# A change to a kernel

A Trainium2 kernel in raw Bass. Each change is traced through the code before it is run; then its result is given, and at the end why.

## The inputs

From the reference program:

~~~python
D_MODEL = 1024
BATCH = 1
SEQ = 256
DEPTH = 2
DEC_BATCH = 8
DEC_SEQ = 1
PAST_LEN = 2048
PAGE_SIZE = 128
N_EVEN = (DEPTH + 1) // 2
N_ODD = DEPTH // 2
GLA_HEADS = 4
GLA_DV = D_MODEL // 2 // GLA_HEADS
GLA_DK = GLA_DV // 2
GLA_KW = GLA_HEADS * GLA_DK
GLA_VW = GLA_HEADS * GLA_DV
GLA_GATE_RANK = 16
GLA_TAU = 16.0
GLA_CHUNK = 16
CONV_CH = D_MODEL // 2
CONV_WIDTH = 31
IN0_SIZES = (GLA_KW, GLA_KW, GLA_VW, GLA_VW, GLA_GATE_RANK, 2 * CONV_CH)
IN0_WIDTH = sum(IN0_SIZES)
MIX0_WIDTH = GLA_VW + CONV_CH
POOL_WINDOWS = (2, 4, 8, 16)
POOL_GROUPS = len(POOL_WINDOWS)
POOL_GC = D_MODEL // POOL_GROUPS
POOL_BUF = max(POOL_WINDOWS) - 1
MOE_GROUPS = 4
MOE_EXPERTS = 4
MOE_TOPK = 2
MOE_FF = 512
ALPHA = (2 * DEPTH) ** 0.25
BETA = (8 * DEPTH) ** -0.25
LN_EPS = 1e-5
kernel_name = "hybrid_gla_conformer_pool_hmoe_step"
~~~

The reference program's inputs, by name, type and shape:

~~~text
x_prompt: float32 [1, 256, 1024]
x_sample: float32 [8, 1, 1024]
state_gla: float32 [1, 8, 4, 64, 128]
state_conv: float32 [1, 8, 30, 512]
state_pool: float32 [1, 8, 15, 1024]
c_prompt: float32 [1, 1024]
c_sample: float32 [8, 1024]
w_ada: float32 [2, 2, 1024, 3072]
b_ada: float32 [2, 2, 3072]
ln_g: float32 [2, 2, 1024]
ln_b: float32 [2, 2, 1024]
w_in_even: float32 [1, 1024, 2576]
w_a2: float32 [1, 16, 256]
b_a: float32 [1, 256]
gla_norm_g: float32 [1, 512]
conv_w: float32 [1, 31, 512]
conv_b: float32 [1, 512]
conv_ln_g: float32 [1, 512]
conv_ln_b: float32 [1, 512]
w_out_even: float32 [1, 1024, 1024]
w_grp_pool: float32 [1, 4, 256, 256]
pool_scale: float32 [1, 1024]
w_out_odd: float32 [1, 1024, 1024]
w_coarse: float32 [2, 1024, 4]
b_coarse: float32 [2, 4]
w_fine: float32 [2, 4, 1024, 4]
b_fine: float32 [2, 4, 4]
w_gate: float32 [2, 4, 4, 1024, 512]
w_up: float32 [2, 4, 4, 1024, 512]
w_down: float32 [2, 4, 4, 512, 1024]
~~~

## The kernel

This version passes the check below. Parts that the changes do not touch are left out, as marked.

~~~python
from contextlib import ExitStack
import numpy as np
import concourse.bass as bass
from concourse import mybir
F32 = mybir.dt.float32
I32 = mybir.dt.int32
BF16 = mybir.dt.bfloat16
ALU = mybir.AluOpType
ACT = mybir.ActivationFunctionType
AX_X = mybir.AxisListType.X
P = 128
D = 1024
KD = D // P
SEQ = 256
NS = 8
T = SEQ + NS
TT = 3
HEADS, DK, DV = 4, 64, 128
TAPS = 31
HIST = TAPS - 1
CC = 4
PBUF = 15
WINDOWS = (2, 4, 8, 16)
EXPERTS = 16
FF = 512
KF = FF // P
C = 32
MAXCH = EXPERTS + (2 * T) // C + 1
STEPS = (T + C - 1) // C
ALPHA = (2 * 2) ** 0.25
EPS = 1e-5
TAU = 16.0
LEVELS = 7
RAMP = 16
NONE = 8192.0
FAR = 1e30
ADA_UNITS, ADA_FRONT = 6, 4
PIECES = [(0, 0, 4), (0, 4, 6), (1, 0, 4), (1, 4, 6), (2, 0, 3), (2, 3, 4), (2, 4, 6), (3, 0, 4), (3, 4, 6)]
V_LNG, V_LNB, V_BA, V_GN, V_CB, V_CLG, V_CLB, V_PS, V_CW = 96, 128, 160, 162, 166, 170, 174, 178, 186
V_ALL = V_CW + TAPS * CC
K_ID, K_ONE, K_TRI = 0, 128, 256
K_MASK = 384
K_SELB = K_MASK + LEVELS * 128
K_TOKENS = K_SELB + NS * DK
K_SLOT = K_TOKENS + SEQ + 4 * NS
K_BASE = K_SLOT + C
K_NCH = K_BASE + MAXCH + 2
K_TOK = K_NCH + STEPS
K_RCNT = K_TOK + TT
K_SELP = K_RCNT + 4 * RAMP
K_SELC = K_SELP + 4 * NS
K_VALID = K_SELC + 2 * NS
K_DESC = K_VALID + TT
K_HEAD = K_DESC + 4
K_NONE = K_HEAD + 7
K_FOLD = K_NONE + EXPERTS
K_ALL = K_FOLD + 20
NSLOT = 10
RING = 6
LATE0 = 3200
HOMES = [[4, 5, 0, 6, 7, 8, 1, 2, 3, 9], [6, 7, 8, 1, 5, 0, 3, 9, 4, 2]]
# ... lines 62 to 75 left out
PLAN = load_plan()
SLOT = dict(PLAN)
FILL = {n: [s for m, s in PLAN[:i + 1] if len(m) == 2].count(SLOT[n]) for i, (n, _) in enumerate(PLAN)}
ORDER = [n for n, _ in PLAN]
def last_held(name):
    return [n for n in ORDER[:ORDER.index(name)] if SLOT[n] == SLOT[name]][-1:]
# ... lines 82 to 120 left out
    def __init__(self, eng, sem):
        self.eng, self.sem, self.value, self.done = eng, sem, {}, []
    def __call__(self, ins, signal=None):
        s = self.sem if signal is None else signal
        ins.then_inc(s, 1)
        self.value[s.name] = self.value.get(s.name, 0) + 1
        self.done.append((s, self.value[s.name]))
        return ins
    def sync(self, back=0):
        if len(self.done) > back:
            self.eng.wait_ge(*self.done[-1 - back])
def build(nc, I, O):
    with ExitStack() as ctx:
        def sb(name, shape, dt=F32):
            return ctx.enter_context(nc.sbuf_tensor(name, shape, dt))
        def sem(name):
            return ctx.enter_context(nc.semaphore(name))
        BIG = 9152 + 128 + 3 * KD * T
# ... lines 139 to 161 left out
        used = [0]
        def part(cols, restart=None):
            if restart is not None:
                used[0] = restart
            a = used[0]
            used[0] += cols
            assert used[0] <= 9152, used[0]
            return work[:, a:a + cols]
# ... lines 170 to 194 left out
        TAPPED = len(tapped)
        SHARED = [(c, j) for c in (1, 3) for j in range(TAPS)] + [(2, j) for j in range(TAPS - 4, TAPS)]
        NSHARED = len(SHARED)
# ... lines 198 to 203 left out
        PW = 16 + SEQ
# ... lines 205 to 210 left out
        silu = part(P, 0)
        hid = part(P)
        hidt = part(P)
        ysb = part(2 * P)
# ... lines 215 to 217 left out
        both = part(2 * TT * C).rearrange("p (i t c) -> p i t c", i=2, t=TT)
        pk = part(TT * C).rearrange("p (t c) -> p t c", t=TT)
        NCH = MAXCH + 1
# ... lines 221 to 243 left out
        tabs = part(2 * NCH)
# ... lines 245 to 255 left out
        banks = ctx.enter_context(nc.psum_tensor("bank", [P, 8, 512], F32))
        bank = [banks[:, i, :] for i in range(8)]
        ASIDE = (12, 13, 14, 22, 23)
        def ada_bank(i):
            if i in ASIDE:
                return bank[7][:, 2 * P:]
            return bank[7 if i < 2 * ADA_UNITS else 3]
        def ada_rows_bank(i):
            return bank[6 if i <= 2 * ADA_UNITS or i == 22 else 2]
        fold = cT[:, 9 * KD:9 * KD + 18].rearrange("p (h w) -> p h w", h=2)
        GFIN, ROUTE = bank[0][:, 0:2 * DV], bank[6][:, 256:512]
        RANKS = bank[0][:, 0:64]
        POOLED = bank[6][:, 0:KD * NS]
        LN_SUM, LN_VAR = [bank[i][:, 0:T] for i in (4, 0, 0, 0)], [bank[i][:, 0:T] for i in (5, 1, 1, 1)]
        GU, TABS = bank[0][:, 0:2 * P], bank[6][:, 2 * P:3 * P]
        GATH, Y = bank[1][:, 0:2 * P], bank[7][:, 0:2 * P]
        SUM = [bank[2 + i // 2][:, SEQ * (i % 2):SEQ * (i % 2 + 1)] for i in range(KD)]
        SAMPLES, SAMPLES_T = bank[6][:, 0:DK], bank[6][:, P:2 * P]
        MEAN_PART, VAR_PART = ([bank[i][:, 0:T] for i in n] for n in ((5, 0, 1, 0), (0, 4, 4, 4)))
        LOGITS, LOGITS_S = [bank[i][:, 0:SEQ] for i in (0, 4)], [bank[i][:, 0:NS] for i in (1, 5)]
        TURNED = 2 * TT + 1
        ACT_TILES = 6
        GROUPS = (3, 0, 1, 2)
        GROUP_TILES = [2 * g + c for g in GROUPS for c in range(2)]
# ... lines 280 to 286 left out
        FINAL_AFFINE = {n: I[n].rearrange("l s d -> (l s) d")[3:4, :] for n in ("ln_g", "ln_b")}
        XT = [banks[:, 0:2, :], banks[:, 2:4, :], banks[0:NS, 6:8, :]]
# ... lines 289 to 299 left out
        def E(name):
            if name not in ev:
                ev[name] = sem(name)
            return ev[name]
        def unit_free(eng, name):
            for n in last_held(name):
                if n[0] == "ada":
                    eng.wait_ge(E("ada_units"), n[1] + 1)
                elif n[0] == "in":
                    eng.wait_ge(E("z_done"), Z_TILES.index((n[1], 3)) + 1)
                else:
                    eng.wait_ge(E(n[0] + "_done"), 4 * (n[1] + 1))
        def unit_ready(pe, name):
            pe.wait_ge(unit_in[SLOT[name]], 16 * FILL[name])
        def held(s):
            return ring[:, s, :] if s < RING else late[:, s - RING, :] if s < NSLOT - 1 else spare
        def at(s):
            return 4096 * (s + 1) if s < RING else 4096 * (RING + 1) + LATE0 + 4096 * (s - RING) if s < NSLOT - 1 else 0
        def gate_first(l, e):
            return at(SLOT[(l, e, 0)]) < at(SLOT[(l, e, 1)])
        def gate_and_up(l, e):
            a, b = sorted(at(SLOT[(l, e, i)]) for i in range(2))
            whole = arena[:, :]
            return bass.AP(whole.tensor, whole.offset + a, [whole.ap[0], (b - a, 2), (1, 4096)])
        def expert_fills(l, e, n):
            per_layer = len(range(e % n, EXPERTS, n))
            return 16 * (l * per_layer + e // n + 1)
        def slot(name, m):
            return held(SLOT[name]).rearrange("p (k n) -> p k n", k=m)
        def bcast(ap, shape):
            return ap.broadcast_to(shape)
        w_in = I["w_in_even"][0]
        zcols = {"q": 0, "k": 256, "v": 512, "g": 1024, "alr": 1536, "ua": 1552, "ug": 2064}
        def ksplit(ap):
            return ap.rearrange("(k p) n -> p k n", p=P)
        def ada_slice(i):
            s, n = divmod(i, ADA_UNITS)
            return ksplit(I["w_ada"][s // 2, s % 2][:, FF * n:FF * (n + 1)])
        def unit_source(name):
            kind, n = name
            if kind == "ada":
                return ada_slice(n)
            if kind == "in":
                a = zcols["q" if n == "qk" else n]
                return ksplit(w_in[:, a:a + FF])
            return ksplit(I["w_out_even" if kind == "out0" else "w_out_odd"][0][:, FF * n:FF * (n + 1)])
        ONCE = {n: sem(n) for n in ("table_ready", "bounds_ready", "hots_ready", "tabs_done", "tabs_copied",
                                 "samples_copied", "samples_turned")}
        M = [{**ONCE, **{n: sem(f"{n}{l}") for n in (
            "pick_half", "picked", "gathered", "chunk_ready", "gu_half", "gu_done", "silu_done", "hid_done", "hid_turned", "down_done", "y_copied", "scat_ready", "scattered")}} for l in range(2)]
        LN_BASE = [0, KD, 2 * KD + 1, 3 * KD + 1]
        VEC_ROWS = []
# ... lines 352 to 358 left out
        N_ROWS, N_SMALL, N_ROUTE = len(VEC_ROWS), 2, 14
        def ln_gain(idx, k):
            return vec[:, V_LNG + KD * idx + k:V_LNG + KD * idx + k + 1]
        def ln_bias(idx, k):
            return vec[:, V_LNB + KD * idx + k:V_LNB + KD * idx + k + 1]
        Z_UNITS = ("qk", "ug", "ua", "v", "g")
        Z_TILES = ([("alr", 0), ("qk", 0), ("la", 0), ("la", 1)] + [("qk", n) for n in range(1, 4)]
                   + [(nm, n) for n in range(4) for nm in ("ug", "ua")] + [(nm, n) for nm in ("v", "g") for n in range(4)])
        Z_BANK = [0, 1, 2, 3, 4, 5, 0] + [4 + i % 2 for i in range(16)]
        Z_BY = ["d" if nm in ("la", "ua") else "a" for nm, _ in Z_TILES]
        Z_COUNT = {w: Z_BY.count(w) for w in "ad"}
        def h_ready(eng, idx, k):
            if k < ACT_TILES:
                eng.wait_ge(E("ln_h"), ACT_TILES * idx + k + 1)
            else:
                eng.wait_ge(E("ln_h_last"), (KD - ACT_TILES) * idx + k - ACT_TILES + 1)
        def z_free(eng, i):
            eng.wait_ge(E("z_copied_" + Z_BY[i]), Z_BY[:i + 1].count(Z_BY[i]))
        def tap(j, c):
            return vec[:, V_CW + j * CC + c:V_CW + j * CC + c + 1]
        ATTENTION = ("v_tr0", "v_tr1", "vs_tr", "hist_done", "o_done", "kl_tr", "conv_rows_tr", "gfin_done", "os_done")
        def attended(name):
            return E("attention_step"), ATTENTION.index(name) + 1
        block = ctx.enter_context(nc.Block())
        @block.sync
        def _(sp):
            sp.dma_start(cs[0:1, 0, :], I["c_prompt"]).then_inc(s_c, 16)
            sp.dma_start(cs[1:9, 0, :], I["c_sample"]).then_inc(s_c, 16)
            sp.dma_start(con[:, 0:K_MASK], I["shape_constants"][:, 0:K_MASK]).then_inc(s_con, 16)
            def fill(name):
                sp.dma_start(slot(name, KD), unit_source(name)).then_inc(unit_in[SLOT[name]], 16)
            def expert_unit(l, i, e):
                name = ("w_gate", "w_up", "w_down")[i if i == 2 or gate_first(l, e) else 1 - i]
                w = I[name][l, e % 4, e // 4]
                return w.rearrange("(k p) n -> p k n" if i == 2 else "(p k) n -> p k n", p=P)
            def fill_expert(l, e, i):
                if i == 0:
                    sp.dma_start(slot((l, e, i), KD), expert_unit(l, i, e)).then_inc(first_in[e % 4], 16)
                elif i == 1:
                    for half in range(2):
                        fill_half(l, e, half)
                else:
                    sp.dma_start(slot((l, e, i), KF), expert_unit(l, i, e)).then_inc(down_in[e % 4], 16)
            def fill_half(l, e, half):
                ks = slice(KD // 2 * half, KD // 2 * (half + 1))
                sp.dma_start(slot((l, e, 1), KD)[:, ks, :], expert_unit(l, 1, e)[:, ks, :])\
                    .then_inc((second_in, second_in2)[half][e % 3], 16)
            def through(l, e):
                return sp.value_load(tab[l][0:1, e + 1:e + 2], min_val=1, max_val=MAXCH)
            def fill_rest(l):
                sp.wait_ge(M[l]["table_ready"], l + 1)
                for e in range(3, EXPERTS):
                    chunks = through(l, e - 3)
                    for half in range(2):
                        sp.wait_ge(M[l][("gu_half", "gu_done")[half]], chunks)
                        fill_half(l, e, half)
                    fill_expert(l, e, 2)
                    sp.wait_ge(M[l]["down_done"], chunks)
                    if e < EXPERTS - 1:
                        fill_expert(l, e + 1, 0)
# ... lines 419 to 505 left out
        def _(pe):
            mm, tr = nc.tensor.matmul, nc.tensor.transpose
            pending = []
            def keep_warm(n, b):
                for _ in range(n):
                    mm(bank[b][:, 0:2 * P], ident, con[:, 0:2 * P], start=True, stop=True)
            def ada_unit(i, columns=True):
                if i == 0:
                    pe.wait_ge(E("cT_ready"), 1)
                if i >= 1:
                    pe.wait_ge(E("ada_rows_copied"), i)
                unit_ready(pe, ("ada", i))
                w = slot(("ada", i), KD)
                for k in range(KD):
                    for hf in range(2):
                        r = 64 * (k % 2) + 32 * hf
                        last = mm(ada_rows_bank(i)[r:r + 32, 0:2 * P], cT[:, 9 * k:9 * k + 32], w[:, k, 2 * P * hf:2 * P * (hf + 1)],
                                  start=(k < 2), stop=(k >= KD - 2), tile_position=(0, r))
                last.then_inc(E("ada_units"), 1)
                if columns:
                    ada_columns()
                pending.append(i)
# ... lines 528 to 540 left out
            def column_sums(name, src, dst):
                n = len(src)
                for i in range(n):
                    last = mm(dst, ones, src[i], start=(i == 0), stop=(i == n - 1))
                last.then_inc(E(name), 1)
            def partial_sums(dst, src, tiles, first):
                for q, m in enumerate(tiles):
                    last = mm(dst[C * q:C * (q + 1), :], ones[:, 0:C], src[:, m, :], start=first is not False, stop=not first,
                              tile_position=(0, C * q))
                return last
            def spread_sum(n, dst, name):
                pe.wait_ge(E("ln_part_copied"), n)
                mm(dst, ones, ln_part[:, :], start=True, stop=True).then_inc(E(name), 1)
            def layer_norm_sum(idx, half):
                pe.wait_ge(E("ln_r"), LN_BASE[idx] + 4 * half + 4)
                last = partial_sums(MEAN_PART[idx], t1, range(4 * half, 4 * half + 4), not half)
                if half:
                    last.then_inc(E("ln_part_done"), 1)
            def layer_norm_sum_x(idx):
                keep_warm(3, 7)
                for half in range(2):
                    pe.wait_ge(E("ln_r"), LN_BASE[idx] + 4 * half + 5)
                    last = partial_sums(MEAN_PART[idx], x, range(4 * half, 4 * half + 4), not half)
                last.then_inc(E("ln_part_done"), 1)
            def layer_norm_mean(idx):
                spread_sum(2 * idx + 1, LN_SUM[idx], "ln_sum")
            def layer_norm_var(idx):
                for half in range(2):
                    pe.wait_ge(E("ln_sq"), 4 * idx + 2 * half + 2)
                    last = partial_sums(VAR_PART[idx], t2, range(4 * half, 4 * half + 4), not half)
                last.then_inc(E("ln_part_done"), 1)
            def layer_norm_spread(idx):
                spread_sum(2 * idx + 2, LN_VAR[idx], "ln_var")
            def token_major(use, src):
                for t in range(TT):
                    n = min(P, T - t * P)
                    for hf in range(2):
                        b = bank[2 * t + hf]
                        for m in range(4):
                            last = tr(b[0:n, P * m:P * (m + 1)], src[:, 4 * hf + m, t * P:t * P + n], ident)
                        last.then_inc(E("tm_tr"), 1)
            def token_major_out():
                def turn_x(t, k):
                    n = min(P, T - t * P)
                    return tr(XT[t][:, k // 4, P * (k % 4):P * (k % 4 + 1)], x[:, k, t * P:t * P + n], ident)
# ... lines 586 to 599 left out
                def part(dst, k, tokens):
                    q = C * (k % 4)
                    return mm(dst[q:q + 20, :], wr[:, l, k, :], h[:, k, tokens], start=(k < 4), stop=(k >= 4),
                              tile_position=(0, q))
# ... lines 604 to 619 left out
            def ranks(l):
                pe.wait_ge(E("route_mask"), l + 1)
                pe.wait_ge(E("tm_a"), TURNED * l + 1)
                flat = mask4.rearrange("p t n -> p (t n)")
                mm(RANKS, tri, flat, start=True, stop=False)
                mm(RANKS[:, 2 * EXPERTS:3 * EXPERTS], ident, con[:, K_NONE:K_NONE + EXPERTS], start=False, stop=False)
                mm(RANKS[:, 3 * EXPERTS:], ones[0:NS, :], flat[0:NS, 2 * EXPERTS:3 * EXPERTS], start=False, stop=False)
                mm(RANKS[:, EXPERTS:3 * EXPERTS], ones, flat[:, 0:2 * EXPERTS], start=False, stop=False)
                for t in range(2, TT + 1):
                    last = mm(RANKS[:, EXPERTS * t:], ones, flat[:, 0:EXPERTS * (TT + 1 - t)], start=False, stop=(t == TT))
                last.then_inc(E("route_ranks"), 1)
            def moe(l):
                m = M[l]
                def gather(n):
                    pe.wait_ge(m["picked"], n)
                    for t in range(TT):
                        for q in range(4):
                            last = mm(GATH[C * q:C * (q + 1), :].rearrange("p (k i) -> p k i", k=KD), pk[:, t, :],
                                      htm[:, t, :].rearrange("p (k q i) -> p q k i", k=KD, q=4)[:, q],
                                      start=(t == 0), stop=(t == TT - 1), tile_position=(0, C * q))
                    last.then_inc(m["gathered"], 1)
                def tables():
                    pe.wait_ge(m["hots_ready"], l + 1)
                    for n in range(2 * TT):
                        i, t = divmod(n, TT)
                        for q in range(4):
                            last = mm(TABS[C * q:C * (q + 1), 0:2 * NCH], hot_r[:, i, t, :],
                                      hot_c[:, i, t].rearrange("p b c -> p (b c)"), start=(n == 0),
                                      stop=(n == 2 * TT - 1), tile_position=(0, C * q))
                    last.then_inc(m["tabs_done"], 1)
                def gate_up(wgu, ks):
                    for k in ks:
                        for q in range(4):
                            cols = wgu[:, :, FF * k:FF * (k + 1)].rearrange("p a (j q i) -> p q a j i", j=KF, q=4)[:, q]
                            last = mm(GU[C * q:C * (q + 1), :].rearrange("p (a j i) -> p a j i", a=2, j=KF),
                                      hgc[:, C * k:C * (k + 1)], cols, start=(k == 0), stop=(k == KD - 1),
                                      tile_position=(0, C * q))
                    return last
                def down(wd):
                    for q in range(4):
                        for dq in range(4):
                            last = mm(Y[C * dq:C * (dq + 1), :], hidt[:, C * q:C * (q + 1)],
                                      wd[:, q, 2 * P * dq:2 * P * (dq + 1)], start=(q == 0), stop=(q == 3),
                                      tile_position=(0, C * dq))
                    last.then_inc(m["down_done"], 1)
                def rows_ready(n):
                    pe.wait_ge(m["scat_ready"], n)
                    pe.wait_ge(m["y_copied"], n)
                def sample_sums(final=False):
                    for q in range(4):
                        last = mm(SAMPLES[C * q:C * (q + 1), :], sct[:, SEQ:], ysb[:, DK * q:DK * (q + 1)], start=False, stop=final,
                                  tile_position=(0, C * q), skip_group_check=True)
                    return last
                def scatter(final=False):
                    for b in range(2):
                        for dq in range(4):
                            r = slice(C * dq, C * (dq + 1))
                            last = mm(SUM[2 * dq + b], ysb[r, P * b:P * (b + 1)], sct[r, 0:SEQ], start=False, stop=final and b == 1,
                                      tile_position=(C * dq, 0), skip_group_check=True)
                    return last
                pe.wait_ge(E("tm_a"), TURNED * l + 2 * TT)
                pe.wait_ge(E("logits_zeroed"), l + 1)
                pe.wait_ge(m["table_ready"], l + 1)
                pe.wait_ge(m["bounds_ready"], l + 1)
                def bounds_of(e0):
                    n = min(3, EXPERTS - e0)
                    word = pe.value_load(bounds[l][0:1, e0 // 3:e0 // 3 + 1], min_val=0, max_val=2 ** 24 - 1)
                    return [pe.snap(((word >> (6 * i)) & 63).with_bounds(min_val=0, max_val=MAXCH)) for i in range(n + 1)]
                first_bounds = bounds_of(0)
                gather(1)
                tables()
                pe.wait_ge(E("tm_a"), TURNED * (l + 1))
                for n in ("y_copied", "scat_ready"):
                    pe.sem_inc(m[n], 1)
                def expert(e, lo, hi):
                    wgu, wd = gate_and_up(l, e), slot((l, e, 2), KF)
                    with pe.Fori(lo, hi) as g:
                        g1, g2 = pe.snap(g + 1), pe.snap(g + 2)
                        pe.wait_ge(m["chunk_ready"], g1)
                        pe.wait_ge(first_in[e % 4], expert_fills(l, e, 4))
                        pe.wait_ge(second_in[e % 3], expert_fills(l, e, 3))
                        gate_up(wgu, range(KD // 2)).then_inc(m["gu_half"], 1)
                        pe.wait_ge(second_in2[e % 3], expert_fills(l, e, 3))
                        gate_up(wgu, range(KD // 2, KD)).then_inc(m["gu_done"], 1)
                        rows_ready(g1)
                        gather(g2)
                        scatter()
                        sample_sums().then_inc(m["scattered"], 1)
                        pe.wait_ge(m["hid_turned"], g1)
                        pe.wait_ge(E("ada_copied"), (5, 9)[l])
                        pe.wait_ge(down_in[e % 4], expert_fills(l, e, 4))
                        down(wd)
# ... lines 712 to 769 left out
            def level(s):
# ... lines 771 to 776 left out
                for hd in range(HEADS):
                    o, r = bank[2 * (s % 2) + hd % 2], slice(DK * (hd % 2), DK * (hd % 2 + 1))
                    for tt in range(n):
                        tq = tt if s <= LEVELS else 1
# ... lines 781 to 810 left out
            def spread_v(i):
                if i >= 2:
                    pe.wait_ge(E("vb_taken"), i - 1)
                for bb in range(2):
                    b = 2 * i + bb
                    for r in range(2):
                        last = mm(bank[2 + i % 2][DK * r:DK * (r + 1), SEQ * bb:SEQ * (bb + 1)].rearrange(
                                      "p (a n) -> p a n", a=2),
                                  con[0:NS, K_SELB + DK * b:K_SELB + DK * (b + 1)], vs4[:, r], start=True, stop=True)
                last.then_inc(E("vb_done"), 1)
            spread_v(0)
            spread_v(1)
            pe.wait_ge(E("level_copied"), LEVELS + 2)
            for hd in range(HEADS):
                o = bank[hd // 2][:, SEQ * (hd % 2):SEQ * (hd % 2 + 1)]
                mm(o.rearrange("p (b t) -> p b t", b=2), vtm[:, 0, P * hd:P * (hd + 1)], att[:, hd, 0:3:2, :],
                   start=True, stop=False)
                last = mm(o[:, P:SEQ], vtm[:, 1, P * hd:P * (hd + 1)], att[:, hd, 1, :], start=False, stop=True)
            last.then_inc(E("attention_step"), 1)
            pe.wait_ge(E("kl_ready"), 1)
# ... lines 831 to 842 left out
            for hd in range(HEADS):
                r = slice(DK * (hd % 2), DK * (hd % 2 + 1))
                for tt in range(2):
                    last = mm(GFIN[r, DV * (hd // 2):DV * (hd // 2 + 1)], kltm[:, 2 * (hd // 2) + tt, r],
                              vtm[:, tt, P * hd:P * (hd + 1)], start=(tt == 0), stop=(tt == 1))
            last.then_inc(E("attention_step"), 1)
            pe.wait_ge(E("o_copied"), 2)
            for i in range(2):
                last = mm(bank[(1, 7)[i]][:, :], ones, t1[:, 2 * i:2 * i + 2, 0:SEQ], start=True, stop=True)
            ada_unit(4)
            pe.wait_ge(E("state_new"), 1)
            for a in range(2):
                for b in range(NS):
                    for hd in (2 * a, 2 * a + 1):
                        r = slice(DK * (hd % 2), DK * (hd % 2 + 1))
                        last = mm(bank[2 + hd % 2][:, NS * a + b:NS * a + b + 1], state[r, b, DV * a:DV * (a + 1)],
                                  q_[r, a, SEQ + b:SEQ + b + 1], start=True, stop=True)
            last.then_inc(E("attention_step"), 1)
            pe.wait_ge(E("os_copied"), 2)
            mm(bank[5][:, 0:HEADS * NS], ones, t1[:, 0:4, SEQ:T], start=True, stop=True).then_inc(E("norm_sums"), 1)
            pe.wait_ge(E("cn_r"), 1)
            pe.wait_ge(E("tap_added"), NSHARED)
            partial_sums(bank[3][:, 0:T], t1[:, CC:], range(CC), None).then_inc(E("norm_sums"), 1)
            pe.wait_ge(E("cn_part_copied"), 1)
            mm(bank[3][:, 0:T], ones, ln_part[:, :], start=True, stop=True).then_inc(E("norm_sums"), 1)
            ada_unit(5, False)
            pe.wait_ge(E("norm_sq"), 1)
            partial_sums(bank[0][:, 0:T], t2, range(HEADS), None).then_inc(E("norm_sums"), 1)
            pe.wait_ge(E("norm_sq"), 3)
            partial_sums(bank[4][:, 0:T], t2[:, CC:], range(CC), None).then_inc(E("norm_sums"), 1)
            ada_columns()
            pe.wait_ge(E("cn_part_copied"), 2)
            mm(bank[4][:, 0:T], ones, ln_part[:, :], start=True, stop=True).then_inc(E("norm_sums"), 1)
            ada_columns()
            ada_unit(6)
# ... lines 878 to 881 left out
            last.then_inc(E("on_spread"), 1)
            def projection(name, idx, src, b0, src_ready, order, units):
                for m in range(KD):
                    if m >= 4:
# ... lines 886 to 895 left out
                    if m == 5:
                        layer_norm_sum(idx, 0)
                    if m in units:
                        ada_unit(units[m])
                layer_norm_sum(idx, 1)
            projection("out0", 0, acc, 0, lambda i: (E("cn_silu"), i + 1) if i < CC else (E("out0_src"), i - CC + 1),
                       (4, 5, 6, 7, 0, 1, 2, 3), {1: 7, 3: 8})
            layer_norm_mean(0)
# ... lines 904 to 913 left out
            pe.wait_ge(E("logits_taken"), 1)
            ada_unit(12, False)
            ranks(0)
            pe.wait_ge(E("tm_a"), 3)
            ada_unit(13)
            ada_unit(14)
# ... lines 920 to 955 left out
            pe.wait_ge(E("grp_copied"), 5)
            projection("out1", 2, t2, 4, lambda i: (E("grp_copied"), i + 1), GROUP_TILES, {3: 18, 5: 19})
            layer_norm_mean(2)
            ada_unit(20)
# ... lines 960 to 970 left out
            ranks(1)
            pe.wait_ge(E("tm_a"), TURNED + 3)
            ada_unit(23)
            ada_columns()
# ... lines 975 to 977 left out
        def _(act):
            fn = nc.scalar.activation
            A = Steps(act, act_n)
            def copy(dst, src, signal=None, scale=1.0):
                return A(fn(dst, src, ACT.Copy, scale=scale), signal)
            def ada_unit(i):
                act.wait_ge(E("ada_units"), i + 1)
                if i >= 2:
                    act.wait_ge(E("ada_tr"), i - 1)
                copy(ada_rows[:, i % 2, :], ada_rows_bank(i)[:, 0:2 * P], E("ada_rows_copied"))
# ... lines 988 to 1000 left out
            def z_tile(i):
# ... lines 1002 to 1006 left out
                elif name == "qk" and n < 2:
                    copy(q_[:, n, :], b[:, 0:T], E("z_copied_a"), scale=DK ** -0.5)
                elif name == "qk":
                    copy(k_[:, n - 2, :], b[:, 0:T], E("z_copied_a"))
# ... lines 1011 to 1018 left out
            def level_exp(s):
                act.wait_ge(E("level_diff"), s)
                A(fn(dE[:, 2 * SEQ * (s % 2):2 * SEQ * (s % 2 + 1)], dE[:, 2 * SEQ * (s % 2):2 * SEQ * (s % 2 + 1)],
                     ACT.Exp), E("level_exp"))
# ... lines 1023 to 1069 left out
                copy(t1[:, 2 * i:2 * i + 2, 0:SEQ], bank[i][:, :].rearrange("p (a t) -> p a t", a=2), E("o_copied"))
            act.wait_ge(*attended("kl_tr"))
            copy(kltm, bank[7][:, :].rearrange("p (a n) -> p a n", a=4), E("kl_copied"))
            taps(55, NSHARED)
            act.wait_ge(*attended("conv_rows_tr"))
            copy(conv_rows[0:HIST + NS, :], bank[5][0:HIST + NS, :], E("conv_rows_copied"))
            act.wait_ge(*attended("gfin_done"))
            copy(gfin, GFIN.rearrange("p (a n) -> p a n", a=2), E("gfin_copied"))
            ada_unit(4)
            act.wait_ge(*attended("os_done"))
            for r in range(2):
                copy(t1[:, r:4:2, SEQ:T], bank[2 + r][:, 0:2 * NS].rearrange("p (a t) -> p a t", a=2), E("os_copied"))
            warmed = iter(range(8))
            def warm_up(func):
                i = next(warmed)
                A(fn(warm[:, i:i + 1], epsb[:, :], func))
            warm_up(ACT.Sqrt)
            act.wait_ge(E("norm_sums"), 2)
            copy(ln_part[:, :], bank[3][:, 0:T], E("cn_part_copied"))
            act.wait_ge(E("norm_c"), 1)
            A(fn(t2[:, 0:4, :], t1[:, 0:4, :], ACT.Square), E("norm_sq"))
            for p in range(2):
                act.wait_ge(E("norm_c"), p + 2)
                c = slice(4 + 2 * p, 6 + 2 * p)
                A(fn(t2[:, c, :], t1[:, c, :], ACT.Square), E("norm_sq"))
            act.wait_ge(E("norm_sums"), 4)
            A(fn(rstd4, bank[0][:, 0:T], ACT.Sqrt, scale=1.0 / DV, bias=epsb[:, 0:1]), E("norm_std"))
            act.wait_ge(E("norm_sums"), 5)
            copy(ln_part[:, :], bank[4][:, 0:T], E("cn_part_copied"))
            ada_unit(5)
            act.wait_ge(E("norm_sums"), 6)
            A(fn(stat[:, :], bank[4][:, 0:T], ACT.Sqrt, scale=1.0 / (C * FF), bias=epsb[:, 0:1]), E("norm_std"))
            warm_up(ACT.Silu)
            for c in range(CC):
                act.wait_ge(E("cn_hat"), c // 2 + 1)
                A(fn(acc[:, 4 + c, :], t1[:, 4 + c, :], ACT.Silu, scale=vec[:, V_CLG + c:V_CLG + c + 1],
                     bias=vec[:, V_CLB + c:V_CLB + c + 1]), E("cn_silu"))
            for i in range(6, 9):
                ada_unit(i)
            def layer_norm(idx, units=()):
                s = idx + 1
                act.wait_ge(E("ln_part_done"), 2 * idx + 1)
                copy(ln_part[:, :], MEAN_PART[idx], E("ln_part_copied"))
                for p in range(4):
                    act.wait_ge(E("ln_c"), 4 * idx + p + 1)
                    A(fn(t2[:, 2 * p:2 * p + 2, :], t1[:, 2 * p:2 * p + 2, :], ACT.Square), E("ln_sq"))
                for i in units[:1]:
                    ada_unit(i)
                act.wait_ge(E("ln_part_done"), 2 * idx + 2)
                copy(ln_part[:, :], VAR_PART[idx], E("ln_part_copied"))
                act.wait_ge(E("ln_var"), idx + 1)
                A(fn(stat[:, :], LN_VAR[idx], ACT.Sqrt, scale=1.0 / (C * D), bias=epsb[:, 0:1]), E("ln_std"))
                for i in units[1:]:
                    ada_unit(i)
                act.wait_ge(E("modulation"), idx + 1)
                for m in range(ACT_TILES):
                    act.wait_ge(E("ln_n"), 4 * idx + m // 2 + 1)
                    A(fn(h[:, m, 0:SEQ], t1[:, m, 0:SEQ], ACT.Identity, scale=ada[:, s, KD + m, 0:1],
                         bias=ada[:, s, m, 0:1]), E("ln_h"))
                if idx == 1:
                    act.wait_ge(E("ln_n"), 4 * idx + 4)
                    ada_unit(16)
                    for i, m in enumerate(GROUP_TILES):
                        A(fn(x[:, m, :], t1[:, m, :], ACT.Identity, scale=ln_scaled[:, 0, KD + m:KD + m + 1],
                             bias=ln_scaled[:, 1, KD + m:KD + m + 1]), E("x_copied"))
                        if i == 3:
                            ada_unit(17)
            def token_major(use, dst, t):
                n = min(P, T - t * P)
                for hf in range(2):
                    act.wait_ge(E("tm_tr"), 2 * TT * use + 2 * t + hf + 1)
                    copy(dst[0:n, t, :].rearrange("p (k m i) -> p m k i", k=KD, m=KD)[:, 4 * hf:4 * (hf + 1)],
                         bank[2 * t + hf][0:n, :].rearrange("p (m i k) -> p m k i", m=4, k=KD), E("tm_a"))
            def routing_logits(l):
                act.wait_ge(E("logits_zeroed"), l + 1)
                act.wait_ge(E("route_logits"), 3 * l + 2)
                A(fn(lgt[:, 0:SEQ], LOGITS[l], ACT.Identity, bias=br[:, l:l + 1]), E("route_lg"))
            def routing_exp(l, i):
                act.wait_ge(E("route_d"), 2 * l + i)
                A(fn(small[5 * i - 4], small[5 * i - 5], ACT.Exp), E("route_e"))
            def moe(l):
                m = M[l]
                act.wait_ge(m["table_ready"], l + 1)
                total = act.value_load(tab[l][0:1, EXPERTS:EXPERTS + 1], min_val=EXPERTS, max_val=MAXCH)
                with act.Fori(0, total) as g:
                    g1 = act.snap(g + 1)
                    act.wait_ge(m["gu_done"], g1)
                    fn(silu, GU[:, 0:P], ACT.Silu).then_inc(m["silu_done"], 1)
                    act.wait_ge(m["down_done"], g1)
                    act.wait_ge(m["scattered"], g1)
                    fn(ysb, Y, ACT.Copy).then_inc(m["y_copied"], 1)
            def route(l, units):
                routing_logits(l)
                token_major(l, htm, 0)
                routing_exp(l, 1)
                token_major(l, htm, 1)
                routing_exp(l, 2)
                if l:
                    act.wait_ge(E("mix0_stored"), 2)
                token_major(l, htm, 2)
                nothing = lambda n: ysb.unsqueeze(1).broadcast_to([P, n, 2 * P])
                act.wait_ge(E("tm_a"), TURNED * l + 2 * TT)
                A(fn(banks[:, 3:6, :].rearrange("p b (a n) -> p (b a) n", a=2), nothing(6), ACT.Copy))
                for i in units:
                    ada_unit(i)
                A.sync()
                A(fn(bank[2].rearrange("p (a n) -> p a n", a=2), nothing(2), ACT.Copy))
                act.wait_ge(M[l]["tabs_copied"], l + 1)
                A(fn(SAMPLES, ysb[:, 0:DK], ACT.Copy), E("tm_a"))
            warm_up(ACT.Sqrt)
            layer_norm(0, (9, 10))
            ada_unit(11)
            route(0, (12, 13, 14))
            moe(0)
            warm_up(ACT.Sqrt)
            layer_norm(1, (15,))
            act.wait_ge(E("pool_rows_tr"), 1)
            for i in range(2):
# ... lines 1188 to 1205 left out
        def _(dve):
            v = nc.vector
            S = Steps(dve, dve_n)
            def tt(out, a, b, op, signal=None):
                return S(v.tensor_tensor(out, a, b, op), signal)
            def ts(out, a, s1, s2, op0, op1, signal=None):
                return S(v.tensor_scalar(out, a, s1, s2, op0, op1), signal)
            def stt(out, a, s, b, op0, op1, signal=None):
                return S(v.scalar_tensor_tensor(out=out, in0=a, scalar=s, in1=b, op0=op0, op1=op1), signal)
            def one_op(out, a, s1, op, signal=None):
                return S(v.tensor_scalar(out, a, s1, None, op), signal)
# ... lines 1217 to 1249 left out
            def fold_norm(s):
                g, b = (ln_scaled[:, i, KD * (s - 1):KD * s].unsqueeze(2).broadcast_to([P, KD, 9]) for i in range(2))
                shift, scale, spare = (ada[:, s, KD * i:KD * (i + 1), :] for i in range(3))
                S.sync()
                tt(spare, scale, b, ALU.mult)
                tt(scale, scale, g, ALU.mult)
                S.sync()
                tt(shift, shift, spare, ALU.add, E("modulation"))
            def modulate0():
                S.sync()
                tt(h[:, :, SEQ:T], x[:, :, SEQ:T], ada[:, 0, KD:2 * KD, 1:9], ALU.mult)
                S.sync()
                tt(h[:, :, SEQ:T], h[:, :, SEQ:T], ada[:, 0, 0:KD, 1:9], ALU.add)
                for k in range(KD):
                    ts(h[:, k, 0:SEQ], x[:, k, 0:SEQ], ada[:, 0, KD + k, 0:1], ada[:, 0, k, 0:1], ALU.mult, ALU.add,
                       E("h0_ready"))
            def projected(name, s, b0):
                S.sync()
                for m in range(KD):
                    dve.wait_ge(E(name + "_done"), m + 1)
                    src = bank[b0 + m % 4][:, 0:T]
                    tt(stat[:, NS * m:NS * (m + 1)], src[:, SEQ:T], ada[:, s, 2 * KD + m, 1:9], ALU.mult)
                    stt(t1[:, m, 0:SEQ], src[:, 0:SEQ], ada[:, s, 2 * KD + m, 0:1], x[:, m, 0:SEQ], ALU.mult, ALU.add,
                        E(name + "_taken"))
                    S.sync(1)
                    tt(t1[:, m, SEQ:T], stat[:, NS * m:NS * (m + 1)], x[:, m, SEQ:T], ALU.add, E("ln_r"))
            def clear_chunk(l):
                S(v.memset(lgt[:, T:], 0.0))
                S(v.memset(mask4[:, TT, :], 0.0))
                S(v.memset(ysb, 0.0))
                S(v.memset(tabf, 0.0))
                S(v.memset(sct, 0.0), E("logits_zeroed"))
            def layer_norm(idx):
                dve.wait_ge(E("ln_sum"), idx + 1)
                for p in range(4):
                    stt(t1[:, 2 * p:2 * p + 2, :], LN_SUM[idx].unsqueeze(1).broadcast_to([P, 2, T]), -1.0 / (C * D),
                        (t1, x)[idx % 2][:, 2 * p:2 * p + 2, :], ALU.mult, ALU.add, E("ln_c"))
                def modulation():
                    ada_copy(idx + 1, 3 if idx == 1 else 0)
                    fold_norm(idx + 1)
                if idx < 2:
                    modulation()
                dve.wait_ge(E("ln_std"), idx + 1)
                S(v.reciprocal(stat[:, :], stat[:, :]))
                S.sync()
                for p in range(4):
                    if idx == 2 and p == 2:
                        modulation()
                    tt(t1[:, 2 * p:2 * p + 2, :], t1[:, 2 * p:2 * p + 2, :],
                       stat[:, :].unsqueeze(1).broadcast_to([P, 2, T]), ALU.mult, E("ln_n"))
                s = idx + 1
                S.sync()
                tt(h[:, :, SEQ:T], t1[:, :, SEQ:T], ada[:, s, KD:2 * KD, 1:9], ALU.mult)
                S.sync()
                tt(h[:, :, SEQ:T], h[:, :, SEQ:T], ada[:, s, 0:KD, 1:9], ALU.add, E("h_samples"))
                for k in range(ACT_TILES, KD):
                    ts(h[:, k, 0:SEQ], t1[:, k, 0:SEQ], ada[:, s, KD + k, 0:1], ada[:, s, k, 0:1], ALU.mult, ALU.add,
                       E("ln_h_last"))
                if idx != 1:
                    scale_x(idx, 0)
            def scale_x(idx, k0):
                for k in range(k0, k0 + 2):
                    ts(x[:, k, :], t1[:, k, :], ln_scaled[:, 0, KD * idx + k:KD * idx + k + 1],
                       ln_scaled[:, 1, KD * idx + k:KD * idx + k + 1], ALU.mult, ALU.add)
# ... lines 1314 to 1333 left out
            def gated(n):
                i = Z_TILES.index(("ua", n))
                dve.wait_ge(E("z_done"), i + 1)
                dve.wait_ge(E("z_copied_a"), Z_BY[:i].count("a"))
                tt(glu[:, n, HIST:HIST + T], bank[Z_BANK[i]][:, 0:T], sg[:, n, :], ALU.mult, E("z_copied_d"))
            def level_diff(s):
                b2 = 2 ** (s - 1)
                S.sync()
                view = lambda ap: ap.rearrange("p (m s j) -> p m s j", s=2, j=b2)
                bb, dd = view(bcum), view(dE[:, 2 * SEQ * (s % 2):2 * SEQ * (s % 2 + 1)])
                m = SEQ // b2
                ref = bb[:, :, 0, b2 - 1:b2].broadcast_to([P, m, b2])
                tt(dd[:, :, 1, :], bb[:, :, 1, :], ref, ALU.subtract)
                tt(dd[:, :, 0, :], ref, bb[:, :, 0, :], ALU.subtract, E("level_diff"))
            def level_qk(s):
                dve.wait_ge(E("level_exp"), s)
                if s >= 3:
                    dve.wait_ge(E("level_done"), s - 1)
                ex = dE[:, 2 * SEQ * (s % 2):2 * SEQ * (s % 2 + 1)].rearrange("p (a t) -> p a t", a=2)
                c = slice(SEQ * (s % 2), SEQ * (s % 2 + 1))
                tt(qt[:, :, c], q_[:, :, 0:SEQ], ex, ALU.mult)
                tt(kt[:, :, c], k_[:, :, 0:SEQ], ex, ALU.mult, E("level_qk"))
# ... lines 1356 to 1377 left out
            def taps(i0, i1):
                for c, j in tap_order[i0:i1]:
                    if j == 0:
                        ts(t1[:, 4 + c, 0:SEQ], glu[:, c, 0:SEQ], tap(0, c), vec[:, V_CB + c:V_CB + c + 1],
                           ALU.mult, ALU.add)
                    else:
                        dve.wait_ge(*newest[c])
                        stt(t1[:, 4 + c, 0:SEQ], glu[:, c, j:j + SEQ], tap(j, c), t1[:, 4 + c, 0:SEQ], ALU.mult, ALU.add,
                            None)
                    newest[c] = S.done[-1]
# ... lines 1388 to 1408 left out
            def state_update(i):
                dve.wait_ge(E("vb_done"), i + 1)
                b = bank[2 + i % 2]
                for a in range(2):
                    pv = b.rearrange("p (b a n) -> p b a n", b=2, a=2)[:, :, a, :]
                    tt(pv, pv, k_[:, a, SEQ + 2 * i:SEQ + 2 * i + 2].unsqueeze(2).broadcast_to([P, 2, DV]), ALU.mult)
                S.sync()
                tt(state[:, 2 * i:2 * i + 2, :], state[:, 2 * i:2 * i + 2, :],
                   b.rearrange("p (b n) -> p b n", b=2), ALU.add, E("state_new") if i == 3 else E("vb_taken"))
# ... lines 1418 to 1511 left out
            def routing(l):
# ... lines 1513 to 1560 left out
                ranks, count = RANKS[:, 0:TT * EXPERTS].rearrange("p (t n) -> p t n", t=TT), RANKS[:, TT * EXPERTS:]
                wide4 = lambda ap, n: ap.unsqueeze(1).unsqueeze(1).broadcast_to([P, 2, TT, n])
                tt(over, count.unsqueeze(2).broadcast_to([P, EXPERTS, STEPS]),
                   con[:, K_NCH:K_NCH + STEPS].unsqueeze(1).broadcast_to([P, EXPERTS, STEPS]), ALU.is_gt)
# ... lines 1565 to 1576 left out
                S.sync()
                tt(past, pslot.unsqueeze(3).broadcast_to([P, 2, TT, NCH + 1]),
                   wide4(con[:, K_BASE:K_BASE + NCH + 1], NCH + 1), ALU.is_ge)
                S.sync()
                S(v.tensor_reduce(psum_c, past, AX_X, ALU.add))
                tt(hot_b, past[:, :, :, 0:NCH], past[:, :, :, 1:NCH + 1], ALU.subtract)
                S.sync(1)
                stt(pslot, psum_c, -float(C), pslot, ALU.mult, ALU.add)
# ... lines 1585 to 1602 left out
                tt(hot_c[:, :, :, 0, :], hot_b,
                   con[:, K_TOK:K_TOK + TT].unsqueeze(1).unsqueeze(3).broadcast_to([P, 2, TT, NCH]), ALU.mult)
                tt(hot_c[:, :, :, 1, :], hot_b, wsel.rearrange("p (i t) -> p i t", i=2).unsqueeze(3).broadcast_to(
                    [P, 2, TT, NCH]), ALU.mult, M[l]["hots_ready"])
                scale_x(2 * l, 6)
                ada_copy(*((2, 0), (3, 4))[l])
            def moe(l):
                m = M[l]
                s = 2 * l + 1
                gate = ada[:, s, 2 * KD:, :]
                dve.wait_ge(m["gathered"], 1)
                S(v.transpose(hgc, GATH), m["chunk_ready"])
                dve.wait_ge(m["tabs_done"], l + 1)
                S(v.tensor_copy(tabs, TABS[:, 0:2 * NCH]), m["tabs_copied"])
                dve.wait_ge(m["tabs_copied"], l + 1)
                dve.wait_ge(m["table_ready"], l + 1)
                total = dve.value_load(tab[l][0:1, EXPERTS:EXPERTS + 1], min_val=EXPERTS, max_val=MAXCH)
                with dve.Fori(0, total) as g:
                    g1, g2 = dve.snap(g + 1), dve.snap(g + 2)
                    dve.wait_ge(m["silu_done"], g1)
                    v.scalar_tensor_tensor(out=hid, in0=silu, scalar=tabs[:, bass.ds(NCH + g, 1)], in1=GU[:, P:2 * P],
                                           op0=ALU.mult, op1=ALU.mult).then_inc(m["hid_done"], 1)
                    dve.wait_ge(m["hid_done"], g1)
                    v.transpose(hidt, hid).then_inc(m["hid_turned"], 1)
                    dve.wait_ge(m["gathered"], g2)
                    v.transpose(hgc, GATH).then_inc(m["chunk_ready"], 1)
                    dve.wait_ge(m["scattered"], g1)
                    v.tensor_scalar(sct, tokens, tabs[:, bass.ds(g, 1)], None, ALU.is_equal)\
                        .then_inc(m["scat_ready"], 1)
                dve.wait_ge(m["scattered"], dve.snap(total + 1))
                raw = stat[:, 0:NS * KD].rearrange("p (k b) -> p k b", k=KD)
                S(v.tensor_copy(smp.rearrange("p (i n) -> p i n", i=2), SAMPLES.unsqueeze(1).broadcast_to([P, 2, DK])),
                  m["samples_copied"])
                for i in range(KD):
                    if i == 4:
                        dve.wait_ge(m["samples_turned"], l + 1)
                        for hf in range(2):
                            r = slice(DK * hf, DK * (hf + 1))
                            view = lambda ap: ap.rearrange("p (q r) b -> p r q b", r=2)
                            tt(view(raw[r]), SAMPLES_T[r].rearrange("p (r h q b) -> p h r q b", r=2, h=2, q=4)[:, hf],
                               view(gate[r, :, 1:9]), ALU.mult)
# ... lines 1644 to 1680 left out
        def _(pool):
            v = nc.gpsimd
            B = Steps(pool, pool_n)
            def store(dst, src):
                stores[0] += 1
                pool.dma_start(dst, src).then_inc(s_out, 16)
# ... lines 1687 to 1737 left out
                def picks(g, g1):
                    v.tensor_tensor(flat, all_r, all_b[:, :, bass.ds(g, 1)].broadcast_to([P, 2 * TT, C]), ALU.mult)\
                        .then_inc(m["pick_half"], 1)
                    pool.wait_ge(m["pick_half"], g1)
                    v.tensor_tensor(pk, both[:, 0], both[:, 1], ALU.add).then_inc(m["picked"], 1)
# ... lines 1743 to 1776 left out
_INS = ["x_prompt", "x_sample", "state_gla", "state_conv", "state_pool", "c_prompt", "c_sample", "w_ada", "b_ada",
# ... lines 1778 to 1780 left out
_OUTS = [(1, SEQ, D), (NS, 1, D), (1, 1, HEADS, DK, DV), (1, 1, HIST, FF), (1, 1, PBUF, D),
         (1, NS, HEADS, DK, DV), (1, NS, HIST, FF), (1, NS, PBUF, D)]
def kernel(**inputs):
# ... lines 1784 to 1790 left out
    for name, a in arrays.items():
        ins[name[3:]] = nc.dram_tensor(name, a.shape, mybir.dt.from_np(a.dtype), kind="ExternalInput").ap()
    outs = [nc.dram_tensor(f"out_{i}", s, F32, kind="ExternalOutput").ap() for i, s in enumerate(_OUTS)]
# ... lines 1794 to 1797 left out
~~~

## The check

Each version is built for the chip and then run in the instruction-level simulator with its race detector on. The run must end, and the outputs must be finite and agree with the reference within bounds. A version can fail by a data race, a semaphore race, a deadlock, NaN or inf, wrong values, a read of memory that it has not written, or a refusal by the build. The simulator fills memory that was never written with NaN and refuses most reads of bytes that still belong to an earlier tile.

## Change 1, to the kernel above

~~~diff
--- before.py
+++ after.py
@@ -390,7 +390,7 @@
             def expert_unit(l, i, e):
                 name = ("w_gate", "w_up", "w_down")[i if i == 2 or gate_first(l, e) else 1 - i]
                 w = I[name][l, e % 4, e // 4]
-                return w.rearrange("(k p) n -> p k n" if i == 2 else "(p k) n -> p k n", p=P)
+                return w.rearrange("(p k) n -> p k n", p=P)
             def fill_expert(l, e, i):
                 if i == 0:
                     sp.dma_start(slot((l, e, i), KD), expert_unit(l, i, e)).then_inc(first_in[e % 4], 16)
@@ -650,8 +650,8 @@
                 def gate_up(wgu, ks):
                     for k in ks:
                         for q in range(4):
-                            cols = wgu[:, :, FF * k:FF * (k + 1)].rearrange("p a (j q i) -> p q a j i", j=KF, q=4)[:, q]
-                            last = mm(GU[C * q:C * (q + 1), :].rearrange("p (a j i) -> p a j i", a=2, j=KF),
+                            cols = wgu[:, :, FF * k + P * q:FF * k + P * (q + 1)]
+                            last = mm(GU[C * q:C * (q + 1), :].rearrange("p (a n) -> p a n", a=2),
                                       hgc[:, C * k:C * (k + 1)], cols, start=(k == 0), stop=(k == KD - 1),
                                       tile_position=(0, C * q))
                     return last
@@ -850,6 +850,7 @@
             for i in range(2):
                 last = mm(bank[(1, 7)[i]][:, :], ones, t1[:, 2 * i:2 * i + 2, 0:SEQ], start=True, stop=True)
             ada_unit(4)
+            ada_unit(5, False)
             pe.wait_ge(E("state_new"), 1)
             for a in range(2):
                 for b in range(NS):
@@ -865,7 +866,6 @@
             partial_sums(bank[3][:, 0:T], t1[:, CC:], range(CC), None).then_inc(E("norm_sums"), 1)
             pe.wait_ge(E("cn_part_copied"), 1)
             mm(bank[3][:, 0:T], ones, ln_part[:, :], start=True, stop=True).then_inc(E("norm_sums"), 1)
-            ada_unit(5, False)
             pe.wait_ge(E("norm_sq"), 1)
             partial_sums(bank[0][:, 0:T], t2, range(HEADS), None).then_inc(E("norm_sums"), 1)
             pe.wait_ge(E("norm_sq"), 3)
@@ -1076,6 +1076,7 @@
             act.wait_ge(*attended("gfin_done"))
             copy(gfin, GFIN.rearrange("p (a n) -> p a n", a=2), E("gfin_copied"))
             ada_unit(4)
+            ada_unit(5)
             act.wait_ge(*attended("os_done"))
             for r in range(2):
                 copy(t1[:, r:4:2, SEQ:T], bank[2 + r][:, 0:2 * NS].rearrange("p (a t) -> p a t", a=2), E("os_copied"))
@@ -1096,7 +1097,6 @@
             A(fn(rstd4, bank[0][:, 0:T], ACT.Sqrt, scale=1.0 / DV, bias=epsb[:, 0:1]), E("norm_std"))
             act.wait_ge(E("norm_sums"), 5)
             copy(ln_part[:, :], bank[4][:, 0:T], E("cn_part_copied"))
-            ada_unit(5)
             act.wait_ge(E("norm_sums"), 6)
             A(fn(stat[:, :], bank[4][:, 0:T], ACT.Sqrt, scale=1.0 / (C * FF), bias=epsb[:, 0:1]), E("norm_std"))
             warm_up(ACT.Silu)
@@ -1168,14 +1168,15 @@
                     act.wait_ge(E("mix0_stored"), 2)
                 token_major(l, htm, 2)
                 nothing = lambda n: ysb.unsqueeze(1).broadcast_to([P, n, 2 * P])
+                ada_unit(units[0])
+                A.sync()
+                A(fn(SAMPLES, ysb[:, 0:DK], ACT.Copy))
                 act.wait_ge(E("tm_a"), TURNED * l + 2 * TT)
                 A(fn(banks[:, 3:6, :].rearrange("p b (a n) -> p (b a) n", a=2), nothing(6), ACT.Copy))
-                for i in units:
+                for i in units[1:]:
                     ada_unit(i)
                 A.sync()
-                A(fn(bank[2].rearrange("p (a n) -> p a n", a=2), nothing(2), ACT.Copy))
-                act.wait_ge(M[l]["tabs_copied"], l + 1)
-                A(fn(SAMPLES, ysb[:, 0:DK], ACT.Copy), E("tm_a"))
+                A(fn(bank[2].rearrange("p (a n) -> p a n", a=2), nothing(2), ACT.Copy), E("tm_a"))
             warm_up(ACT.Sqrt)
             layer_norm(0, (9, 10))
             ada_unit(11)
@@ -1617,10 +1618,12 @@
                 dve.wait_ge(m["tabs_copied"], l + 1)
                 dve.wait_ge(m["table_ready"], l + 1)
                 total = dve.value_load(tab[l][0:1, EXPERTS:EXPERTS + 1], min_val=EXPERTS, max_val=MAXCH)
+                columns = lambda ap: ap.rearrange("p (i j) -> p i j", j=KF)
                 with dve.Fori(0, total) as g:
                     g1, g2 = dve.snap(g + 1), dve.snap(g + 2)
                     dve.wait_ge(m["silu_done"], g1)
-                    v.scalar_tensor_tensor(out=hid, in0=silu, scalar=tabs[:, bass.ds(NCH + g, 1)], in1=GU[:, P:2 * P],
+                    v.scalar_tensor_tensor(out=hid.rearrange("p (j i) -> p i j", j=KF), in0=columns(silu),
+                                           scalar=tabs[:, bass.ds(NCH + g, 1)], in1=columns(GU[:, P:2 * P]),
                                            op0=ALU.mult, op1=ALU.mult).then_inc(m["hid_done"], 1)
                     dve.wait_ge(m["hid_done"], g1)
                     v.transpose(hidt, hid).then_inc(m["hid_turned"], 1)
~~~

### Trace

1. The hunks in order.
 - `expert_unit`: the w_down source changes from `(k p)` to `(p k)`; the slot and `down_in` stay.
 - `gate_up`: `cols` becomes a contiguous 128-column run per q, and the GU view becomes `p (a n)` (bank 0).
 - PE: `ada_unit(5, False)` moves from after the third `norm_sums` to before the `state_new` wait (bank 6, `ada_units`).
 - ACT: `ada_unit(5)` moves to before `os_done` (`ada_rows`, `ada_rows_copied`).
 - `route`: `units[0]` and the SAMPLES zeroing (bank 6, columns 0:64) move ahead of the zeroing of banks 3 to 5. The wait on `tabs_copied` goes, and the seventh `tm_a` increment moves to the bank 2 zeroing.
 - DVE `moe`: hid is written through a permuted view, with silu and GU read as `(i j)`.

2. Does the expert layout still match? GU[32q+c, n] now holds feature 128q+n, in both the gate half and the up half. DVE reads column 4i+j (`columns`, j=4, i=32) and writes hid column 32j+i, so hid[32q+c, 32j+i] is feature 128q+4i+j. `v.transpose(hidt, hid)` works in 32×32 blocks, as the Trainium skill says of the Vector engine, so hidt[32q+i, 32j+c] holds that feature. With p=32q+i this is feature 4p+j.
 `down` multiplies hidt[:, 32j:32j+32] by `wd[:, j, ...]`, which under `(p k)` is row 4p+j. By numbers: q=0, i=0, j=0 gives feature 0 and row 0; q=1, i=5, j=2 gives 128+20+2=150, with p=37 and 4·37+2=150; q=3, i=31, j=3 gives 511, with p=127 and row 511. All three hunks agree.

3. Are the operands legal? The moving AP is [128, 2, 128] and the output [32, 2, 128], so 256 columns lie in one bank. The DVE views are all [128, 32, 4] fp32. One tensor input is in PSUM, in0 and the scalar are in SBUF, and partitions start at 0. The down DMA moves 4 rows of 1024 into a [128, 4, 1024] slot, with the same byte count and the same increment of 16. The semaphores in the loop are unchanged: `hid_done` still comes before the transpose.

4. Can the moved PE `ada_unit(5, False)` be met? It waits `ada_rows_copied` ≥ 5, given by ACT's `ada_unit(4)`, which needs `ada_units` ≥ 5 from the PE instruction just ahead. No loop there. `unit_ready` waits for a fill whose slot waits name earlier users; the sync queue's fill lines are left out.
 Bank 6 between the new and the old place: the os products use banks 2 and 3, the norm sums 5 and 3. None is bank 6. The read of unit 4's rows has finished, through the wait of 5.

5. Can ACT's `ada_unit(5)` hang before `os_done`? It waits `ada_units` ≥ 6, which PE now gives before `state_new`, and `ada_tr` ≥ 4. That needs the columns of unit 3, which the `ada_columns()` printed after the opening `ada_unit(i)` calls turns. If `pending` lagged by one, the fourth would come only after the fifth norm sum, and ACT would block `os_copied`.
 `ada_columns` is left out. The printed calls speak against a lag: 5 is queued with `False`, and two explicit `ada_columns()` calls then clear 4 and 5. On that reading `ada_tr` is 4 right after unit 4. The buffer `ada_rows[:, 1]` held unit 3 and is free at that count.

6. Does the early zeroing of SAMPLES collide with earlier users of bank 6? In layer 0, PE waits `logits_taken` before `ada_unit(12, False)`, which by its name follows the reading of ROUTE; the DVE lines are left out. ACT copies unit 12 out of bank 6, `A.sync()` waits for that copy, then SAMPLES is written. Units 13 and 14 use bank 2, so no later row product overwrites columns 0:64. ysb is zero by `logits_zeroed`, awaited in `routing_logits`.

7. The removed wait kept ACT off bank 6 while PE wrote TABS and DVE read it. What keeps `tables()` behind the new SAMPLES write? `tm_a` ≥ 6 does not, since the sixth increment precedes it on ACT. In layer 0, PE's `ada_unit(14)` waits `ada_rows_copied` ≥ 14, given by ACT's copy of unit 13, which is issued after SAMPLES. The Trainium skill describes ScalarE as strict FIFO; the original already let one signal cover the unsynced bank 2 zeroing ahead of it. `ada_unit(14)` is printed ahead of the left-out stretch that must hold `moe(0)`, so TABS follows.

8. Layer 1: the call `route(1, ...)` is left out. ASIDE and `ada_rows_bank` point to units 22 (bank 6) and 23 (bank 2). PE's `ada_unit(23)` waits only `ada_rows_copied` ≥ 23, which precedes SAMPLES, so that alone is not enough. The printed `ada_columns()` after it turns unit 23 and must read its rows, hence a count of 24, which ACT raises after SAMPLES. `tables()` of layer 1 is therefore also behind, provided `ada_columns` waits for the rows it reads. Were the first unit 21, row product 22 would spoil SAMPLES, but nothing printed suggests that.

9. Does TABS' `start=(n == 0)` damage SAMPLES? It clears the bits of bank 6, not the data. `sample_sums` with `start=False` then overwrites on its first write and adds afterwards, and the data is zero either way. The first round multiplies zero ysb and zero sct, so finite zeros land in all 64 columns and all four quadrants.

10. Does the seventh `tm_a` still cover what PE needs? PE waits `TURNED * (l + 1)` before `scatter` and `sample_sums`. ACT's order is SAMPLES, banks 3 to 5, the remaining units, `A.sync()`, then bank 2 with the increment. Everything is zeroed by then; the sync also keeps the bank 2 zeroing behind the last read of rows there. The count per layer stays 6+1=7.
 Moving `units[0]` ahead of the banks 3 to 5 zeroing crosses only a wait on ACT's own `tm_a`, so it adds no cycle. Without `tabs_copied`, ACT enters `moe` sooner, but its first write of silu waits `gu_done`, which follows `tables()` on PE.

11. Weighing: the riskiest new access is the SAMPLES write against the TABS products in bank 6. For layer 0, `pe.wait_ge(E("ada_rows_copied"), i)` in `ada_unit(14)` closes it; for layer 1 the `ada_columns()` after `ada_unit(23)` does, in part through unseen lines. The weight permutation checks exactly. What is left is the hidden state of `pending` and the hidden unit list of layer 1. The forecast is a pass.

Verdict before the run: it passes the check (chance of passing: 85 in 100).

### Result

The version failed with a data race.

~~~text
PsumBankConflict: PSUM bank conflict (core 0): PE WRITE(bank) and the earlier DVE READ(bank) both use PSUM bank 6, partitions 0-31, and nothing orders them: the earlier instruction is DVE instruction #288 and engine PE is only synchronized with DVE instructions through #287.
Prior Instruction I-6621 : DVE TensorCopy wait:S[tabs_done]>=1 out=[dt.float32@arena_set+30885:[[44288, 128], [1, 68]]] in=[dt.float32@bank_set+3328:[[4096, 128], [1, 68]]]  update:S[tabs_copied]++1
Current Instruction I-1714 :  PE Matmult out=[dt.float32@bank_set+3072:[[4096, 32], [1, 64]]] in=[dt.float32@arena_set+29056:[[44288, 128], [1, 64]], dt.float32@arena_set+29568:[[44288, 128], [1, 32]]] start_tensor_calc=False stop_tensor_calc=False tile_size=(128, 32) tile_position=(0, 0) 
~~~

## Trying a fix

The message names a PE Matmult writing bank 6, columns 0 to 63, which is `sample_sums`, and an earlier DVE TensorCopy, #288, reading 68 columns from column 256: the copy of TABS into `tabs`. PE is synchronized only through DVE #287, the transpose that raises `chunk_ready`; the copy follows it. Before the change, ACT waited `tabs_copied` before the SAMPLES zeroing that raised the seventh `tm_a`, and PE awaited that count, so the copy reached PE through ACT. Removing `act.wait_ge(M[l]["tabs_copied"], l + 1)` cut that path in both layers; `tm_a` now covers only the zeroing. With TABS and SAMPLES both in bank 6, a repair has to put the copy before the first sample product. A PE wait between `tables()` and the expert loop does so for both layers and leaves the early zeroing in place.

~~~diff
--- before.py
+++ after.py
@@ -690,4 +690,5 @@
                 tables()
                 pe.wait_ge(E("tm_a"), TURNED * (l + 1))
+                pe.wait_ge(m["tabs_copied"], l + 1)
                 for n in ("y_copied", "scat_ready"):
                     pe.sem_inc(m[n], 1)
~~~

PE now passes DVE #288 before any expert product. No cycle is added: the copy needs `gathered` and `tabs_done`, both raised by PE ahead of the new wait. `tabs_copied` is shared by the layers, but its second increment follows the second `tables()`, hence the wait for one. What remains is a second fault in layer 1, where the order of the SAMPLES zeroing before TABS likely rests on the left-out `ada_columns` and unit list. That risk is small. Chance of passing: 88 in 100.

The patched version passed the check.

The run confirms that the PE wait on `tabs_copied` cures the race and that the simulated run ends without a deadlock; the patched version was not run on a chip. The added wait is for `l + 1`, so it is for one in layer 0 only; in layer 1 it is for two, because both layers raise the same semaphore. The PE wait also holds back the first gate and up products, in bank 0 and not 6, as the kernel before the change did through `tm_a`. A wait ahead of `sample_sums` would leave that overlap but stand in the loop. No run tested the other hunks alone.

## Why change 1 failed

The deciding rule is in both the message and the Trainium skill: PSUM must be guarded by bank and quadrant, so disjoint columns do not help. Once the path through ACT is cut, nothing in the first trip ahead of `sample_sums` orders it behind the copy, since PE itself raises the first `y_copied` and `scat_ready`.

On a chip an overlap would raise the collision error and can spoil the data. The intervening matmuls make it unlikely in time, but nothing excludes it (not run).

The trace in hindsight. Step 7 went wrong first. It said "The removed wait kept ACT off bank 6 while PE wrote TABS and DVE read it", and then looked only for a replacement order between ACT's write and `tables()`. It assumed the wait had a single beneficiary.

Step 10 asked "Does the seventh `tm_a` still cover what PE needs?" and counted only the zeroings. Its "Everything is zeroed by then" leaves out the read of TABS. Step 9 even ran the first `sample_sums` in bank 6, but only for written bits and zero data.

Listing the waits of the first trip would have shown it: `rows_ready(1)` is met by `pe.sem_inc(m[n], 1)`, and `chunk_ready` ≥ 1 comes from the DVE instruction before the copy. What `picked` carries rests on Pool lines that are left out, but the message shows that it does not reach the copy. Step 11 therefore named the wrong riskiest access. The order it claimed between the early SAMPLES write and TABS drew no complaint in the patched version.

To carry over. When a wait is removed ahead of an instruction that signals, list every engine that waits on that signal and recheck what it learned through the removed wait, including reads of other columns of the same PSUM bank and quadrant, in the first loop trip where primed semaphores order nothing.
